# A change to a kernel

A Trainium2 kernel in raw Bass. Each change is traced through the code before it is run; then its result is given, and at the end why.

## The inputs

From the reference program:

~~~python
D_MODEL = 1024
BATCH = 1
SEQ = 512
DEPTH = 2
GRID_W = 64
CTX_LEN = 256
D_MIX = D_MODEL
BRANCH_W = D_MIX // 2
A_HEADS = 8
A_QK = BRANCH_W // (2 * A_HEADS)
A_V = 2 * A_QK
CONV_W = 3
C_HEADS = 8
C_HEAD_DIM = BRANCH_W // C_HEADS
NA_KH = 8
NA_KW = 16
D_GROUPS = 8
D_GROUP_W = BRANCH_W // D_GROUPS
Q_BLOCK = 128
ROPE_BASE = 10000.0
EPS = 1e-6
N_EVEN = (DEPTH + 1) // 2
N_ODD = DEPTH // 2
EVEN_IN = 8 * BRANCH_W
ODD_IN = 6 * BRANCH_W
N_MIXERS = 2
N_ATTN_LAYERS = (DEPTH + 1) // 2
N_SGU_LAYERS = DEPTH // 2
N_HEADS = 16
N_KV_HEADS = 4
HEAD_DIM = 64
Q_PER_KV = N_HEADS // N_KV_HEADS
WINDOW = 128
BLOCK = 128
Q_DIM = N_HEADS * HEAD_DIM
KV_DIM = N_KV_HEADS * HEAD_DIM
QKV_DIM = Q_DIM + 2 * KV_DIM
ALIBI_MAX_BIAS = 8.0
CHUNK = 128
SGU_HALF = 3 * D_MODEL
N_SGU_GROUPS = 8
SGU_GROUP_DIM = SGU_HALF // N_SGU_GROUPS
D_FF = 2816
CONV_WIDTH = 3
_drawn_inputs = setup_inputs
def setup_inputs(seed=0):
    out = dict(first_inputs(seed))
    for name, value in second_inputs(seed + 1).items():
        if name != "x":
            out[name + "_2"] = value
    return out
def setup_inputs(seed=0):
    import zlib
    import numpy as np
    out = dict(_drawn_inputs(seed))
    spreads = {}
    factors = {'lam_a': 8.0,
     'rpb_c': 6.061,
     'sgu_ln_g_2': 4.099,
     'sgu_ln_b_2': 8.0,
     'sgu_b_s_2': 2.931,
     'ffn_conv_b_2': 3.935}
    for name, (base, spread) in spreads.items():
        noise = np.random.default_rng([zlib.crc32(name.encode()), seed]).standard_normal(out[name].shape)
        drawn = base * np.exp(spread * noise) if base else spread * noise
        out[name] = __import__('jax').numpy.asarray(drawn.astype(out[name].dtype))
    for name, factor in factors.items():
        out[name] = (out[name] * factor).astype(out[name].dtype)
    return out
~~~

## The kernel

This version passes the check below. Parts that the changes do not touch are left out, as marked.

~~~python
import math
from contextlib import ExitStack
import numpy as np
import concourse.bass as bass
from concourse import mybir
from concourse.alu_op_type import AluOpType as ALU
ACT = mybir.ActivationFunctionType
AX = mybir.AxisListType.X
F32 = mybir.dt.float32
F32R = mybir.dt.float32r
ds = bass.ds
P = 128
D = 1024
KT = D // P
TX, TC = 512, 256
TA = TX + TC
# ... lines 17 to 54 left out
def build_kernel(nc, dram, out):
    with ExitStack() as ctx:
# ... lines 57 to 67 left out
        mats = sb("mats", [P, 4, P])
        ident, ones, blk = (mats[:, i, :] for i in range(3))
# ... lines 70 to 75 left out
        root = sb("root", [P, 6])
# ... lines 77 to 79 left out
        eps = sb("eps", [P, 1])
# ... lines 81 to 95 left out
        ps = ctx.enter_context(nc.psum_tensor("ps", [P, 8, 512], F32))
# ... lines 97 to 151 left out
        so, sqh = place("so", 25600, [8, TX]), parts("sqh", 25600, [8, TX])
        sql, skl = parts("sql", 8192, [8, TX]), parts("skl", 13312, [4, TX])
        svp = place("svp", 24576, [3, 256])
        ESTK, OSTK, SSTK = ([(FIRST[k] + 1 + i) % RING for i in range(2)] for k in ("out0", "out1", "wo"))
        est0 = nc.alloc_sbuf_tensor_at("est0", [P, 2, TA], F32R, offset=temp_at)
        esb0 = nc.alloc_sbuf_tensor_at("esb0", [P, 2, TA], F32R, offset=late_at)
        esb1 = nc.alloc_sbuf_tensor_at("esb1", [P, TA], F32R, offset=wave_at)
        esb3 = parts("esb3", A0 + 15360 + 3 * TA, [TA])
        def stack(b, a):
            at = slice(a * TA, a * TA + TA)
            return (whi[:, ESTK[b], at].bitcast(F32R), wlo[:, ESTK[b], at].bitcast(F32R),
                    esb0[:, a, :] if b == 0 else (esb1, esb3)[a][:, :])
        def staged(hp):
            return (est0[:, 0, :], est0[:, 1, :]) if hp == 0 else (eql[:, hp - 1, :], ekl[:, hp - 1, :])
        squares_at = {"mixpre0": 20480, "ffnpre0": 26624, "mixpre1": 8192, "ffnpre1": 26624}
        squares = {k: place(f"squares_{k}", at, [KT, TX]) for k, at in squares_at.items()}
        sq = [temp[:, i * TA:(i + 1) * TA] for i in range(2)]
        acc = temp[:, 2 * TA:3 * TA]
        gu = [temp[:, i * 1024:(i + 1) * 1024].rearrange("p (j n) -> p j n", j=2) for i in range(2)]
        tap = [place(f"tap{i}", 19456 + i * 512, [TX])[:, :] for i in range(2)]
        gel = place("gel", 31744, [TX])[:, :]
        rx, rc, sums = ps[:, 7, :], ps[:, 6, TC:2 * TC], ps[:, 6, 48:54]
        rc0 = ps[:, 2, 0:TC]
        banks_flat = ps[:, :, :].rearrange("p b n -> p (b n)")
        halves_tile, halves_rx = banks_flat[:, 2304:2816], banks_flat[:, 3328:3840]
        half_sums = ps[:, 7, 448:452]
        xsums, csums = ps[:, 6, 48:52], ps[:, 6, 52:54]
        ug = [temp[:, i * 1024:(i + 1) * 1024].rearrange("p (j n) -> p j n", j=2) for i in range(2)]
        raw_loaded = [sem(f"raw_loaded{i}") for i in range(RING)]
        split_done = sem("split_done")
        panel_done = sem("panel_done")
        params_in, consts_in, out_done = sem("params_in"), sem("consts_in"), sem("out_done")
        x_in, ctx_in = [sem(f"x_in{i}") for i in range(2)], sem("ctx_in")
        dve_order, act_order = sem("dve_order"), sem("act_order")
        mod_rows, mod_cols = sem("mod_rows"), sem("mod_cols")
        wide_done = sem("wide_tile_done")
        cond_ready = sem("cond_ready")
        mod_ready = sem("mod_ready")
        NORMS = ["pre0", "post0", "pre1", "post1", "mixpre0", "mixpost0", "ffnpre0", "ffnpost0",
                 "mixpre1", "mixpost1", "ffnpre1"]
        HALVED = ["post1", "mixpost0", "ffnpost0", "mixpost1"]
        AHEAD_OF = {"post1": "mixpre0", "mixpost0": "ffnpre0", "ffnpost0": "mixpre1", "mixpost1": "ffnpre1"}
        SPREAD_PRE = list(AHEAD_OF.values())
        WHOLE = [k for k in NORMS if k not in HALVED]
        MM_AT = {k: 2 * i for i, k in enumerate(WHOLE)}
        HALF_AT = {k: 4 * i for i, k in enumerate(HALVED)}
        SQ_AT = {k: sum(KT + (j in HALVED) for j in NORMS[:i]) for i, k in enumerate(NORMS)}
        BY_TILE = {"pre1": 0}
        ADDS = KT - 2
        TREE = 4
        ADDED = {k: 0 if k == "pre1" else KT - 1 if k == "pre0" else TREE if "pre" in k else ADDS for k in NORMS}
        CTX_SQ, CTX_ADD = KT, KT - 1
        ADD_AT = {k: sum(ADDED[j] for j in NORMS[:i]) for i, k in enumerate(NORMS)}
        n_sq = sem("norm_squares")
        n_acc = sem("norm_added")
        n_mm = sem("norm_summed")
        n_rt = sem("norm_root")
        n_tile = sem("norm_tile_summed")
        h_mm, h_rt, h_tile = sem("half_norm_summed"), sem("half_norm_root"), sem("half_tile_done")
        c_sq, c_acc, c_mm, c_rt = (sem(n) for n in ("ctx_squares", "ctx_added", "ctx_summed", "ctx_root"))
        c_full = sem("ctx_pre1_full")
        c_hi, c_ok = sem("ctx_pre1_hi"), sem("ctx_norms_done")
        C_AT = {"post0": 0, "pre1": KT}
        rx_copied = sem("root_copied")
        out_half = sem("out_last_half")
        cast_ahead = sem("second_panel_cast")
        n_full = {k: sem(f"{k}_full") for k in ("pre0", "pre1")}
        n_hi = {k: sem(f"{k}_hi") for k in NORMS if "pre" in k}
        n_ok = {k: sem(f"{k}_done") for k in NORMS if "pre" in k}
        n_post = sem("post_norm_done")
        POSTS = [k for k in NORMS if "post" in k]
        LEFT, RIGHT = slice(0, 256), slice(256, 512)
        PARTS = [(kt, at) for at in (LEFT, RIGHT) for kt in range(3)] + [(kt, slice(0, TX)) for kt in range(3, KT)]
        JOINED = {k: len(PARTS) - KT if k in HALVED else 0 for k in POSTS}
        POST = {k: sum(KT + JOINED[j] for j in POSTS[:i]) for i, k in enumerate(POSTS)}
        e_free, zed, cb_in, sg_in, b_free = (sem(n) for n in ("e_free", "z_made", "cb_copied",
                                                              "gate_b_made", "b_made"))
        b_read = sem("b_banks_read")
        rot_done = sem("rope_done")
        mod_in, mod1_in, mod_used, late_in = ([sem(f"mod_in{i}") for i in range(6)], sem("mod1_in"),
                                                sem("mod_used"), sem("late_in"))
        ea = {k: sem(f"even_{k}") for k in ("scores", "negmax", "exp", "probs", "transposed",
                                            "stack", "bank_shared", "copied", "pv", "out", "hi", "lo", "sq", "sums", "var", "root",
                                            "inverse", "spread", "normed", "mixed", "lam", "lam_exp")}
        oa = {k: sem(f"odd_{k}") for k in ("scores", "negmax", "exp", "transposed", "bank_shared",
                                           "copied", "copied_dve", "pv", "out", "hi", "lo", "bias_in", "bias",
                                           "inverse", "spread", "normed", "mixed_hi", "mixed_d", "mixed")}
        o_free = sem("odd_free")
        fo = {k: sem(f"fourier_{k}") for k in ("const", "folded", "half", "copied", "full", "out")}
        y_free = sem("out_panels_free")
        Y_AT = {"out0": 0, "out1": 4, "wo": 9, "ffn0_out": 14, "sgu_out": 22, "ffn1_out": 30}
        v_free = sem("v_copied")
        alibi_ready, dist_in = sem("alibi_ready"), sem("dist_in")
        sa = {k: sem(f"swa_{k}") for k in ("scores", "negmax", "exp", "transposed", "copied", "copied_dve", "pv", "out",
                                           "hi", "lo", "k_hi", "k_lo", "v_prev", "inverse", "spread", "scaled",
                                           "mixed_hi", "mixed")}
# ... lines 248 to 251 left out
        sg = {k: sem(f"sgu_{k}") for k in ("v", "moments", "root", "normed", "gelu", "gated",
# ... lines 253 to 274 left out
        def _(sp):
            sp.dma_start(pc[:], dram["params"]).then_inc(params_in, 16)
            sp.dma_start(mats[:], dram["mats"]).then_inc(params_in, 16)
# ... lines 278 to 352 left out
        def _(pe):
# ... lines 354 to 389 left out
            def joined_pair(n, hi, lo, parts_made, post):
                pe.wait_ge(split_done, n + 2)
                for part, (kt, at) in enumerate(PARTS):
                    pe.wait_ge(parts_made, part + 1)
                    for i in range(2):
                        for j in range(2):
                            last = mm3(ps[:, 2 * i + j, at], w(n + i, 0, kt, at=j * P), w(n + i, 1, kt, at=j * P),
                                       hi[:, kt, at], lo[:, kt, at], part == 0, kt == KT - 1, skip_group_check=True)
# ... lines 398 to 410 left out
            def third_panel(n, key):
                pe.wait_ge(split_done, n + 1)
                for j in range(2):
                    for kt in range(KT):
                        if (j, kt) == (1, 0):
                            pre_sums(key)
                        elif (j, kt) == (1, 5):
                            spread(key, range(4))
# ... lines 419 to 427 left out
            def token_panel(n, bank, tiles, hi, lo):
                pe.wait_ge(split_done, n + 1)
                for t in range(tiles):
# ... lines 431 to 474 left out
            def column_sums(tile, tiles, first, last):
                for t in tiles:
                    done = pe.matmul(ps[:, 6, 48 + t:49 + t], tile[:, t * P:(t + 1) * P], ones[:, 0:1],
                                     start=first and t == tiles[0], stop=last, skip_group_check=True)
                return done
            def last_out_panel(n, bank, hi, lo, norm, kts=range(KT)):
                pe.wait_ge(split_done, n + 1)
                for i, kt in enumerate(kts):
                    last = x_part(n, bank, 0, kt, hi, lo, i == 0, i == KT - 1)
                last.then_inc(out_half, 1)
                def part(i, at):
                    return mm3(halves_tile[:, at], w(n, 0, kts[i], at=P), w(n, 1, kts[i], at=P),
                               hi[:, kts[i], at], lo[:, kts[i], at], i == 0, i == KT - 1)
                last_tile_in_halves(part, KT, norm).then_inc(panel_done, 1)
            def last_tile_in_halves(part, kts, norm):
                for i in range(kts):
                    last = part(i, LEFT)
                last.then_inc(h_tile, 1)
                half_acc_sums(norm, 0)
                for i in range(kts):
                    if i == 3:
                        half_last_sums(norm, 0)
                    elif i == 6:
                        half_spread(norm, 0)
                        half_acc_sums(norm, 1)
                    last = part(i, RIGHT)
                return last
            def half_column_sums(tile, half, first, last):
                for t in range(2 * half, 2 * half + 2):
                    done = pe.matmul(half_sums[:, t:t + 1], tile[:, t * P:(t + 1) * P], ones[:, 0:1],
                                     start=first and t % 2 == 0, stop=last, skip_group_check=True)
                return done
            def half_acc_sums(key, half):
                if half == 0:
                    pe.wait_ge(n_acc, ADD_AT[key] + ADDS)
                half_column_sums(acc, half, True, False)
            def half_last_sums(key, half):
                pe.wait_ge(n_sq, SQ_AT[key] + KT + half)
                half_column_sums(sq[1], half, False, True).then_inc(h_mm, 1)
            def half_spread(key, half):
                pe.wait_ge(h_rt, HALF_AT[key] + 2 * half + 2)
                for t in range(2 * half, 2 * half + 2):
                    last = pe.matmul(halves_rx[:, t * P:(t + 1) * P], root[:, t:t + 1].broadcast_to([P, P]), ident,
                                     start=True, stop=True)
                last.then_inc(h_mm, 1)
            def sums_by_tile(key, tiles):
                for kt in range(KT):
                    pe.wait_ge(n_sq, SQ_AT[key] + kt + 1)
# ... lines 523 to 528 stand in the diff
                column_sums(acc, range(4), True, False)
            def last_sums(key):
                pe.wait_ge(n_sq, SQ_AT[key] + KT)
                column_sums(sq[1], range(4), False, True).then_inc(n_mm, 1)
            def pre_sums(key, tiles=range(4)):
                pe.wait_ge(n_acc, ADD_AT[key] + (KT - 1 if key == "pre0" else TREE))
                if key == "pre0":
                    pe.wait_ge(c_acc, CTX_ADD)
                column_sums(acc, tiles, True, True).then_inc(n_mm, 1)
            def spread(key, tiles):
                pe.wait_ge(n_rt, MM_AT[key] + 2)
                for t in tiles:
                    o = rx[:, t * P:(t + 1) * P] if t < 4 else rc0[:, (t - 4) * P:(t - 3) * P]
                    last = pe.matmul(o, root[:, t:t + 1].broadcast_to([P, P]), ident, start=True, stop=True)
                last.then_inc(n_mm, 1)
            def ctx_sums(i):
                pe.wait_ge(c_acc, CTX_ADD + ADDS * (i + 1))
                column_sums(acc, range(4, 6), True, False)
                pe.wait_ge(c_sq, CTX_SQ + KT * (i + 1))
                column_sums(sq[1], range(4, 6), False, True).then_inc(c_mm, 1)
            def ctx_spread(i):
                pe.wait_ge(c_rt, 2 * i + 2)
                for t in range(2):
                    last = pe.matmul(rc[:, t * P:(t + 1) * P], root[:, 4 + t:5 + t].broadcast_to([P, P]), ident,
                                     start=True, stop=True)
                last.then_inc(c_mm, 1)
            def transposed(o, in_):
                return pe.transpose(o, in_, ident)
            def warm_array(times):
                for _ in range(times):
                    pe.matmul(ps[:, 7, :], ident, mats.rearrange("p m n -> p (m n)"), start=True, stop=True)
            def first_panel(kts):
                for kt in kts:
                    pe.wait_ge(n_ok["pre0"], kt + 1)
                    x_part(0, 0, 0, kt, h1hi, h1lo, kt == 0, kt == KT - 1)
                    ctx_part(0, 4, 0, kt, h1hi, h1lo, kt == 0, kt == KT - 1)
                    x_part(0, 1, 1, kt, h1hi, h1lo, kt == 0, kt == KT - 1)
            pe.wait_ge(params_in, 32)
            warm_array(13)
            pe.wait_ge(cond_ready, 2)
            pre_sums("pre0", range(6))
            for g in range(4):
                mod_panel(0, 2 * g)
                if g == 2:
                    pe.wait_ge(mod_ready, 1)
# ... lines 574 to 577 left out
                if g == 0:
                    spread("pre0", range(6))
# ... lines 580 to 679 left out
            def head_sums(t, sums):
                pe.wait_ge(ea["sq"], t + 1)
                for c in range(6):
                    last = pe.matmul(sums[:, 2 * c:2 * c + 2], esq[:, t, c * P:(c + 1) * P],
                                     blk[:, 0:P:64], start=True, stop=True)
                last.then_inc(ea["sums"], 1)
# ... lines 686 to 706 left out
            def head_spread(t):
# ... lines 708 to 712 left out
                last.then_inc(ea["spread"], 1)
            p0 = FIRST["out0"]
            kts0 = (4, 5, 6, 7, 0, 1, 2, 3)
            def out0_part(k, i):
# ... lines 717 to 720 left out
                for j in range(2):
                    x_part(p0 + k, 2 * k + j, j, kt, h1hi, h1lo, i == 0, i == KT - 1)
                    last = ctx_part(p0 + k, 4 + k, j, kt, h1hi, h1lo, i == 0 and j == 0, i == KT - 1,
                                    skip_group_check=True)
                if i == KT - 1:
                    last.then_inc(panel_done, 1)
            pe.wait_ge(ea["exp"], 96)
            out0_part(0, 0)
            head_sums(3, head_sums_at(3))
            out0_part(0, 1)
            out0_part(0, 2)
            pe.wait_ge(ea["out"], 8)
            head_spread(0)
            out0_part(0, 3)
            out0_part(1, 0)
            for t in range(1, 4):
                head_spread(t)
                out0_part(1, t)
            for i in range(4, KT):
                out0_part(0, i)
                out0_part(1, i)
            def out_projection(phase, norm, hi, lo, parts_made, kts=range(KT)):
                p0 = FIRST[phase]
                for k in range(4):
                    s = k % 2
                    if k >= 2:
                        pe.wait_ge(y_free, Y_AT[phase] + k - 1)
                        pe.wait_ge(n_sq, SQ_AT[norm] + 2 * (k - 1))
                    if k == 0:
                        paced_panel(p0, (0, 1), None, hi, lo, parts_made, kts)
                    elif k < 3:
                        feature_panel(p0 + k, (2 * s, 2 * s + 1), None, hi, lo, kts)
                    else:
                        last_out_panel(p0 + k, 3, hi, lo, norm, kts)
            pe.wait_ge(y_free, Y_AT["out0"] + 1)
            pe.wait_ge(n_sq, SQ_AT["post0"] + 2)
            pe.wait_ge(c_sq, CTX_SQ + 2)
            feature_panel(p0 + 2, (0, 1), 4, h1hi, h1lo, kts0)
            pe.wait_ge(y_free, Y_AT["out0"] + 2)
            pe.wait_ge(n_sq, SQ_AT["post0"] + 4)
            pe.wait_ge(c_sq, CTX_SQ + 4)
            pe.wait_ge(split_done, p0 + 4)
            for j in range(2):
                for i, kt in enumerate(kts0):
                    last = x_part(p0 + 3, 2 + j, j, kt, h1hi, h1lo, i == 0, i == KT - 1)
            last.then_inc(out_half, 1)
            for i, kt in enumerate(kts0):
                ctx_part(p0 + 3, 5, 0, kt, h1hi, h1lo, i == 0, i == KT - 1)
# ... lines 769 to 777 stand in the diff
            sums_by_tile("pre1", range(4))
            spread("pre1", range(4))
            pe.wait_ge(c_rt, 1)
            mod_panel(1, 11)
            p0 = FIRST["odd"]
            paced_pair(p0, h1hi, h1lo, n_ok["pre1"])
            mod_columns(1, 10)
            mod_columns(1, 11)
            ctx_spread(0)
            feature_panel(p0 + 2, (4, 5), None, h1hi, h1lo)
            pe.wait_ge(o_free, 1)
            feature_panel(p0 + 3, (0, 1), None, h1hi, h1lo)
            ctx_sums(1)
            pe.wait_ge(o_free, 2)
            feature_panel(p0 + 4, (2, 3), None, h1hi, h1lo, between=lambda: ctx_spread(1))
            pe.wait_ge(o_free, 3)
            feature_panel(p0 + 5, (4, 5), None, h1hi, h1lo)
            pe.wait_ge(o_free, 5)
            pe.wait_ge(c_ok, C_AT["pre1"] + KT)
            feature_panel(p0 + 6, (0, 1), 2, h1hi, h1lo)
            pe.wait_ge(o_free, 6)
            feature_panel(p0 + 7, (4, 5), 3, h1hi, h1lo)
            pe.wait_ge(split_done, p0 + 9)
            for t in range(6):
                if t in (0, 3):
                    pe.wait_ge(o_free, 7 + t // 3)
                last = wide_tile(p0 + 8, 0, OV_BANK[t], t, h1hi, h1lo)
            last.then_inc(panel_done, 1)
            wide_second_half(p0 + 9, OV_BANK, h1hi, h1lo)
            feature_panel(p0 + 10, (6, 7), None, h1hi, h1lo)
            pe.wait_ge(fo["folded"], 4)
            pe.wait_ge(o_free, 10)
            for t in range(2):
                for f in range(4):
                    for c in range(2):
                        at = f % 2 * 256 + c * P
                        last = pe.matmul(ps[:, 2 + 2 * t + f // 2, at:at + P],
                                         fold[:, f, c * 256 + t * P:c * 256 + t * P + P],
                                         small[:, c * P:c * P + P], start=True, stop=True)
                    if f % 2:
                        last.then_inc(fo["half"], 1)
            feature_panel(p0 + 11, (0, 1), None, h1hi, h1lo)
            pe.wait_ge(fo["copied"], 1)
            for f in range(4):
                last = pe.matmul(ps[0:1, 2, f * P:f * P + P], oud[:, f, 256:257], small[:, 0:P], start=True, stop=True)
# ... lines 823 to 889 left out
            def odd_spread(hp):
                pe.wait_ge(oa["inverse"], hp + 1)
                b = (0, 1, 2, 0)[hp]
                for t in range(4):
                    for a in range(2):
                        at = 32 + 8 * hp + 2 * t + a
                        last = pe.matmul(ps[64 * a:64 * a + 64, b, t * P:t * P + P],
                                         stat[:, at:at + 1].broadcast_to([P, 64]), ident, start=True, stop=True)
                last.then_inc(oa["spread"], 1)
# ... lines 899 to 989 left out
            def swa_spread(u):
# ... lines 991 to 993 left out
                for j in range(2):
                    for half in range(2):
                        at = 32 + 4 * (u % 4) + 2 * half + j
                        to = u % 2 * 256 + j * P
                        last = pe.matmul(ps[64 * half:64 * half + 64, 7, to:to + P],
                                         stat[:, at:at + 1].broadcast_to([P, 64]), ident, start=True, stop=True)
                last.then_inc(sa["spread"], 1)
# ... lines 1001 to 1097 left out
            spread("mixpre1", range(4))
# ... lines 1099 to 1112 left out
            for g in range(SG_GROUPS):
                last = pe.matmul(ps[:, 2 + g // 4, g % 4 * P:g % 4 * P + P], ones, wst[:, g, :], start=True, stop=True)
# ... lines 1115 to 1125 left out
                if k == 1:
                    pe.wait_ge(sg["rows_copied"], 2)
                if k >= 2:
                    pe.wait_ge(u_scaled, k - 1)
                feature_panel(p0 + k, (2 * s, 2 * s + 1), None, h2hi, h2lo)
                if k == 1:
                    pe.wait_ge(sg["normed"], 4)
                    pe.wait_ge(sg["v"], 24)
                    mixed_tokens(0)
                if k >= 2:
                    pe.wait_ge(sg["gated"], 2 * (k - 1))
                if k:
                    mixed_tokens(k)
            long_out("sgu_out", "mixpost1", ST // 2, sg["gated"])
            ffn(1)
        @block.scalar
        def _(act):
            order = [0, 0]
            def step(ins):
                order[1] += 1
                ins.then_inc(act_order, 1)
                act.wait_ge(act_order, order[0] + order[1])
            def tell(ins, done, value):
                ins.then_inc(done, 1)
                act.wait_ge(done, value)
            def copy(o, in_, func=ACT.Identity, **kw):
                return act.activation(o, in_, func, **kw)
            def square(key, kt, src, at=slice(0, TX), **kw):
                if key in BY_TILE:
                    if kt >= 2:
                        act.wait_ge(n_tile, (KT - 1) * BY_TILE[key] + kt - 1)
                elif kt >= 2:
                    act.wait_ge(n_acc, ADD_AT[key] + max(1, kt - 2))
                if kt < 2 and key != "pre0":
                    before = NORMS[NORMS.index(key) - 1]
                    if before in HALVED:
                        act.wait_ge(h_mm, HALF_AT[before] + 3)
                    else:
                        act.wait_ge(n_mm, MM_AT[before] + 1)
                copy(sq[kt % 2][:, at], src, ACT.Square, **kw).then_inc(n_sq, 1)
            def ctx_square(i, kt, src):
                if kt >= 2:
                    act.wait_ge(c_acc, CTX_ADD + ADDS * i + max(1, kt - 2))
                elif i:
                    act.wait_ge(c_mm, 1)
                copy(sq[kt % 2][:, TX:TA], src, ACT.Square).then_inc(c_sq, 1)
            def norm_root(key, tiles=range(4)):
                act.wait_ge(n_mm, MM_AT[key] + 1)
                tell(copy(root[:, tiles[0]:tiles[-1] + 1], sums[:, tiles[0]:tiles[-1] + 1], ACT.Sqrt, bias=eps[:, 0:1],
                          scale=1.0 / D), n_rt, MM_AT[key] + 1)
            def half_root(key, half):
                act.wait_ge(h_mm, HALF_AT[key] + 2 * half + 1)
                tell(copy(root[:, 2 * half:2 * half + 2], half_sums[:, 2 * half:2 * half + 2], ACT.Sqrt, bias=eps[:, 0:1],
                          scale=1.0 / D), h_rt, HALF_AT[key] + 2 * half + 1)
            def ctx_root(i):
                act.wait_ge(c_mm, 2 * i + 1)
                tell(copy(root[:, 4:6], csums, ACT.Sqrt, bias=eps[:, 0:1], scale=1.0 / D), c_rt, 2 * i + 1)
            def hi_parts(key, hi, layer):
                for kt in range(KT):
                    full = sq[kt % 2]
                    act.wait_ge(n_full[key], kt + 1)
                    copy(hi[:, kt, 0:TX], full[:, 0:TX], bias=modc[layer][:, kt, 0:1]).then_inc(n_hi[key], 1)
            def cast_part(n, half):
                slot, at = n % RING, slice(1024 * half, 1024 * half + 1024)
                act.wait_ge(raw_loaded[slot], 16 * (n // RING + 1))
                copy(whi[:, slot, at].bitcast(F32R), raw[:, slot, at]).then_inc(cast_ahead, 1)
            def halves_to_scaled(post, tile_bias, last_panel, keep_tile, hi_first, gain, cast):
                key = AHEAD_OF[post]
                def hi(part):
                    kt, at = PARTS[part]
                    act.wait_ge(n_post, POST[post] + part + 1)
                    copy(h2hi[:, kt, at], x[:, kt, at], scale=gain(kt)).then_inc(n_hi[key], 1)
                def full_square(kt):
                    copy(squares[key][:, kt, :], x[:, kt, :], ACT.Square).then_inc(n_sq, 1)
                act.wait_ge(h_tile, HALVED.index(post) + 1)
                square(post, KT - 1, halves_tile[:, LEFT], LEFT, **tile_bias)
                half_root(post, 0)
                if hi_first:
                    hi(0)
                act.wait_ge(panel_done, last_panel + 1)
                square(post, KT - 1, halves_tile[:, RIGHT], RIGHT, **tile_bias)
                if not hi_first:
                    hi(0)
                half_root(post, 1)
                hi(1)
                keep_tile().then_inc(y_free, 1)
                hi(2)
                for part in range(3, len(PARTS)):
                    hi(part)
                    full_square(PARTS[part][0])
                    if PARTS[part][0] in (3, 4):
                        cast_part(cast, PARTS[part][0] - 3)
                norm_root(key)
            def root_copy(key, count):
                act.wait_ge(n_mm, MM_AT[key] + 2)
                tell(copy(rxs[:], rx), rx_copied, count)
            def mod_row(layer, k):
                n = 12 * layer + k
                act.wait_ge(mod_used, n + 1)
                if n >= 2:
                    act.wait_ge(mod_cols, n - 1)
                copy(mod_row_buffer(layer, k), mod_bank(layer, k)).then_inc(mod_rows, 1)
# ... lines 1228 to 1232 left out
            act.preload_act_table(ACT.Sqrt)
# ... lines 1234 to 1238 left out
            for kt in range(KT):
                if kt >= 2:
                    act.wait_ge(c_acc, max(1, kt - 2))
                copy(sq[kt % 2][:, TX:TA], cx[:, kt, :], ACT.Square).then_inc(c_sq, 1)
            norm_root("pre0", range(6))
            mod_row(0, 0)
            mod_row(0, 1)
            for kt in range(KT):
                full = sq[kt % 2]
                act.wait_ge(n_full["pre0"], 2 * (kt + 1))
                copy(h1hi[:, kt, TX:TA], full[:, TX:TA], bias=modc[0][:, kt, 1:2]).then_inc(n_hi["pre0"], 1)
                copy(h1hi[:, kt, 0:TX], full[:, 0:TX], bias=modc[0][:, kt, 0:1]).then_inc(n_hi["pre0"], 1)
                if kt < 6:
                    mod_row(0, kt + 2)
# ... lines 1253 to 1259 left out
            for e in range(8):
                s = e % 2
                if e == 4:
                    mod_row(1, MOD1_AFTER.index(e))
# ... lines 1264 to 1281 left out
                if e == 1:
                    for k in range(8, 12):
                        mod_row(0, k)
                if e in MOD1_AFTER:
                    mod_row(1, MOD1_AFTER.index(e))
# ... lines 1287 to 1291 left out
            for j in range(4):
# ... lines 1293 to 1296 left out
                if e in MOD1_AFTER:
                    mod_row(1, MOD1_AFTER.index(e))
# ... lines 1299 to 1308 left out
                if e + 1 in MOD1_AFTER:
                    mod_row(1, MOD1_AFTER.index(e + 1))
            act.wait_ge(ea["lam"], 1)
            tell(copy(lam4[:, 0:2], lam4[:, 0:2], ACT.Exp), ea["lam_exp"], 1)
            def even_exp(u, m):
# ... lines 1314 to 1321 left out
                act.activation(prob[u % 3][:, m, 0:n], flat[:, at:at + n], ACT.Exp,
                               bias=stat[:, 2 * (u % 4) + m:2 * (u % 4) + m + 1],
# ... lines 1324 to 1332 left out
            def even_square(hp):
                copy(esq[:, hp, :], eot[:, hp, :], ACT.Square).then_inc(ea["sq"], 1)
# ... lines 1335 to 1354 left out
                    even_square(hp - 1)
                elif (t, a) == (5, 0):
                    even_out(hp, 0)
            even_copy(last_unit, 1)
            act.preload_act_table(ACT.Sqrt)
            even_out(3, 1)
            even_square(3)
            act.wait_ge(ea["var"], 4)
            tell(copy(stat[:, 32:80], stat[:, 32:80], ACT.Sqrt, scale=1.0 / 64), ea["root"], 1)
            def out_copy(phase, norm, dst, gain, bias=None, banks=(0, 2, 0, 3)):
                act.preload_act_table(ACT.Sqrt)
                for k in range(3):
                    n, b = FIRST[phase] + k, banks[k]
                    for j in range(2):
                        act.wait_ge(panel_done, n + 1)
                        kw = dict(bias=par(bias, 2 * k + j)) if bias else {}
                        square(norm, 2 * k + j, ps[:, b + j, :], **kw)
                    if bias:
                        step(copy(dst[:, 2 * k, 0:TX], ps[:, b, :], bias=par(bias, 2 * k)))
                        last = copy(dst[:, 2 * k + 1, 0:TX], ps[:, b + 1, :], bias=par(bias, 2 * k + 1))
                    else:
                        last = copy(dst[:, 2 * k:2 * k + 2, 0:TX], ps[:, b:b + 2, :])
                    last.then_inc(y_free, 1)
                b = banks[3]
                kw = [dict(bias=par(bias, t)) if bias else {} for t in (6, 7)]
                act.wait_ge(out_half, 2 if phase == "out1" else 3)
                square(norm, 6, ps[:, b, :], **kw[0])
                copy(dst[:, 6, 0:TX], ps[:, b, :], **kw[0]).then_inc(y_free, 1)
                halves_to_scaled(norm, kw[1], FIRST[phase] + 3,
                                 lambda: copy(dst[:, 7, 0:TX], halves_tile, **kw[1]), False, gain,
                                 FIRST["qkv" if phase == "out1" else "ffn0_in"] + 2)
            for k in range(4):
                n, s = FIRST["out0"] + k, k % 2
                if k < 3:
                    act.wait_ge(panel_done, n + 1)
                else:
                    act.wait_ge(out_half, 1)
                for j in range(2):
                    square("post0", 2 * k + j, ps[:, 2 * s + j, :])
                if k == 3:
                    copy(y1[:, 6:8, 0:TX], ps[:, 2:4, :]).then_inc(y_free, 1)
                    norm_root("post0")
                    act.wait_ge(panel_done, n + 1)
                for j in range(2):
                    ctx_square(0, 2 * k + j, ps[:, 4 + s, j * TC:(j + 1) * TC])
# ... lines 1400 to 1408 stand in the diff
            hi_parts("pre1", h1hi, 1)
            mod_row(1, 11)
            def odd_out(k):
                b, s = k // 2, k % 2
                if b < 4 or b == 5:
                    act.wait_ge(panel_done, FIRST["odd"] + k + 1)
                if b == 4:
                    for t in range(3 * s, 3 * s + 3):
                        if t < 5:
                            act.wait_ge(wide_done, 6 + t)
                        else:
                            act.wait_ge(panel_done, FIRST["odd"] + 10)
                        last = copy(ov[:, t, :], ps[:, OV_BANK[t], :])
                        if t % 3 < 2:
                            step(last)
                else:
                    at = ((0, 2), (4, 0), (2, 4), (0, 4), None, (6, 0))[b][s]
                    dst = (oq, ogn, oud, ok, None, ogd)[b][:, 2 * s:2 * s + 2, :]
                    func = ACT.Silu if b in (1, 5) else ACT.Identity
                    if b == 3:
                        step(copy(dst[:, :, TX:TA], ps[:, 2 + s, :].rearrange("p (j n) -> p j n", j=2)))
                    last = copy(dst[:, :, 0:TX], ps[:, at:at + 2, :], func, scale=-0.125 if b == 0 else 1.0)
                tell(last, o_free, k + 1)
            odd_out(0)
            odd_out(1)
            for kt in range(KT):
                act.wait_ge(c_ok, C_AT["post0"] + kt + 1)
                ctx_square(1, kt, cx[:, kt, :])
            odd_out(2)
            ctx_root(1)
            odd_out(3)
            for kt in range(KT):
                act.wait_ge(c_full, kt + 1)
                copy(h1hi[:, kt, TX:TA], sq[kt % 2][:, TX:TA], bias=modc[1][:, kt, 1:2]).then_inc(c_hi, 1)
            def load_bias(hp):
                if hp:
                    act.wait_ge(oa["bias_in"], 16 * hp)
                if hp >= 2:
                    act.wait_ge(oa["negmax"], 8 * (hp - 1))
                act.dma_start(bias_t[hp % 2], dram["rpb"][2 * hp:2 * hp + 2, :, :, :].rearrange("a p r n -> p a r n"))\
                    .then_inc(oa["bias_in"], 16)
            def odd_hi(hp):
                slot, at = OSTK[hp // 2], hp % 2 * TA
                act.wait_ge(panel_done, FIRST["odd"] + 11 + hp // 2)
                copy(whi[:, slot, at:at + TX].bitcast(F32R), oq[:, hp, :]).then_inc(oa["hi"], 1)
# ... lines 1454 to 1476 left out
            def odd_exp(p, a):
# ... lines 1478 to 1482 left out
                act.activation(oprob[p % 3][:, a, :], flat[:, a * TA:a * TA + TA], ACT.Exp, scale=-1.0,
                               bias=stat[:, at:at + 1], accum_out=stat[:, 32 + 2 * p + a:33 + 2 * p + a])\
# ... lines 1485 to 1512 left out
            for k in range(4):
                act.wait_ge(q_scaled, k + 1)
                for j in range(2 * k, 2 * k + 2):
                    copy(sqh[:, j, :], sq8[:, j, :], bias=par("b_qkv", j)).then_inc(sa["hi"], 1)
            act.wait_ge(q_scaled, 5)
            for j in range(2):
                step(copy(sk2[:, j, :], sk2[:, j, :], bias=bq8[:, j:j + 1], scale=-0.125))
# ... lines 1520 to 1523 left out
            def swa_exp(u):
# ... lines 1525 to 1528 left out
                for q in range(4):
                    act.wait_ge(sa["negmax"], 5 * u + 3 + q // 2 * 2)
                    act.activation(
                        sprob[u % 4][:, q, k0:256],
                        ps[:, 2 * (u % 2) + q // 2, q % 2 * 256 + k0:q % 2 * 256 + 256], ACT.Exp, scale=-1.0,
                        bias=stat[:, o + q:o + q + 1], accum_out=stat[:, 16 + o + q:17 + o + q])\
# ... lines 1535 to 1562 left out
            def ffn(layer):
# ... lines 1564 to 1566 left out
                for n in range(FT):
# ... lines 1568 to 1571 left out
                    tell(copy(tap[s], gu[s][:, 0, :], scale=par("cw2", c0 + n), bias=par("cb", c0 + n)),
# ... lines 1573 to 1594 left out
            def final_roots():
                act.preload_act_table(ACT.Sqrt)
                for t in range(4):
# ... lines 1598 to 1601 left out
                    copy(stat[:, 4 + t:5 + t], stat[:, t:t + 1], ACT.Sqrt, bias=eps[:, 0:1], scale=1.0 / D)\
                        .then_inc(n_rt, 1)
            def long_copy(phase, norm, gain, cast):
                p0 = FIRST[phase]
                act.preload_act_table(ACT.Sqrt)
# ... lines 1607 to 1616 left out
            for g in range(6):
                for t in range(4):
# ... lines 1619 to 1622 left out
                    copy(vtok[:, 4 * g:4 * g + 4, t, :],
                         ps[:, 4 * (g % 2) + t, :].rearrange("p (d n) -> p d n", d=4),
                         ACT.Gelu_apprx_tanh, scale=root[:, t:t + 1]).then_inc(sg["v"], 1)
# ... lines 1626 to 1629 left out
            tell(copy(stat[:, 8:12], stat[:, 4:8], ACT.Sqrt, bias=eps[:, 0:1]), sg["root"], 1)
# ... lines 1631 to 1637 left out
        def _(dve):
# ... lines 1639 to 1643 left out
            def tell(ins, done, value):
                ins.then_inc(done, 1)
                dve.wait_ge(done, value)
# ... lines 1647 to 1662 left out
            def add_square(key, kt):
                dve.wait_ge(n_sq, SQ_AT[key] + kt + 1)
                a, b = (sq[0], sq[1]) if kt == 1 else (acc, sq[kt % 2])
                tell(dve.tensor_tensor(acc[:, 0:TX], a[:, 0:TX], b[:, 0:TX], ALU.add), n_acc, ADD_AT[key] + kt)
            def add_ctx_square(i, kt):
                dve.wait_ge(c_sq, CTX_SQ + KT * i + kt + 1)
                a, b = (sq[0], sq[1]) if kt == 1 else (acc, sq[kt % 2])
# ... lines 1670 to 1674 left out
            def norm_inverse(key, tiles=4):
                dve.wait_ge(n_rt, MM_AT[key] + 1)
                tell(dve.reciprocal(root[:, 0:tiles], root[:, 0:tiles]), n_rt, MM_AT[key] + 2)
            def half_inverse(key, half):
                at = slice(2 * half, 2 * half + 2)
                dve.wait_ge(h_rt, HALF_AT[key] + 2 * half + 1)
                tell(dve.reciprocal(root[:, at], root[:, at]), h_rt, HALF_AT[key] + 2 * half + 2)
# ... lines 1682 to 1687 left out
            def ctx_inverse(i):
                dve.wait_ge(c_rt, 2 * i + 1)
                tell(dve.reciprocal(root[:, 4:6], root[:, 4:6]), c_rt, 2 * i + 2)
            def pre_norm(key, hi, lo, mul, shift):
                dve.wait_ge(n_mm, MM_AT[key] + 2)
                def low(kt):
                    full = sq[kt % 2]
# ... lines 1695 to 1698 left out
                for kt in range(KT):
                    full = sq[kt % 2]
# ... lines 1701 to 1708 left out
            def ctx_pre_norm(hi, lo, mul, shift):
                dve.wait_ge(c_mm, 4)
                def low(kt):
                    dve.wait_ge(c_hi, kt + 1)
                    dve.scalar_tensor_tensor(out=lo[:, kt, TX:TA], in0=sq[kt % 2][:, TX:TA], scalar=shift(kt),
                                             in1=hi[:, kt, TX:TA].bitcast(F32), op0=ALU.add, op1=ALU.subtract)\
                        .then_inc(c_ok, 1)
                for kt in range(KT):
                    if kt >= 2:
                        dve.wait_ge(c_ok, C_AT["pre1"] + kt - 1)
                    dve.scalar_tensor_tensor(out=sq[kt % 2][:, TX:TA], in0=cx[:, kt, :], scalar=mul(kt), in1=rc,
# ... lines 1720 to 1770 left out
            step(dve.memset(eps[:], EPS))
# ... lines 1772 to 1778 left out
            for kt in range(1, KT):
                dve.wait_ge(c_sq, kt + 1)
                a, b = (sq[0], sq[1]) if kt == 1 else (acc, sq[kt % 2])
# ... lines 1782 to 1810 left out
            def first_low(kt):
                full = sq[kt % 2]
# ... lines 1813 to 1818 left out
            for g in range(4):
# ... lines 1820 to 1822 left out
                for kt in range(2 * g, 2 * g + 2):
                    full = sq[kt % 2]
# ... lines 1825 to 1838 left out
            def rope(n):
                side, j = ROPE[n]
                src, tmp = (eq, ek)[side][:, j, 0:TX], acc[:, 0:TX]
                dve.wait_ge(e_free, 2 * side + j // 2 + 1)
                step(dve.stream_shuffle(tmp, src, [lane ^ 8 for lane in range(32)]))
                step(dve.tensor_tensor(tmp, tmp, wave[:, 1, :], ALU.mult))
                step(dve.tensor_tensor(src, src, wave[:, 0, :], ALU.mult))
                tell(dve.tensor_tensor(src, src, tmp, ALU.add), rot_done, n + 1)
# ... lines 1847 to 1904 left out
            def head_variance(t):
                heads = stat[:, 32 + 12 * t:44 + 12 * t]
                step(dve.scalar_tensor_tensor(out=heads, in0=heads, scalar=64 * EPS, in1=heads, op0=ALU.mult, op1=ALU.mult))
                dve.wait_ge(ea["sums"], t + 1)
# ... lines 1909 to 1938 left out
            dve.wait_ge(ea["root"], 1)
# ... lines 1940 to 1944 left out
            for t in range(4):
                if t >= 2:
                    gated_head(t)
                dve.wait_ge(ea["spread"], t + 1)
# ... lines 1949 to 1953 left out
            for k in range(4):
                split_at(p0 + k + 2)
                for kt in ((), (1,), (2, 3), (4, 5))[k]:
                    add_square("post0", kt)
                    add_ctx_square(0, kt)
            add_square("post0", 6)
            norm_inverse("post0")
            dve.wait_ge(y_free, Y_AT["out0"] + 4)
            dve.wait_ge(n_mm, MM_AT["post0"] + 2)
            for kt in range(KT):
                normed("post0", y1, kt, lambda kt: gmul[:, kt, 0:1])
# ... lines 1965 to 1974 left out
            for kt in range(KT):
                step(dve.scalar_tensor_tensor(out=y1c[:, kt, :], in0=y1c[:, kt, :], scalar=gmul[:, kt, 1:2],
                                              in1=rc, op0=ALU.mult, op1=ALU.mult))
                tell(dve.tensor_tensor(cx[:, kt, :], cx[:, kt, :], y1c[:, kt, :], ALU.add), c_ok, C_AT["post0"] + kt + 1)
# ... lines 1979 to 2017 left out
            def odd_max(p):
# ... lines 2019 to 2021 left out
                if t == 0:
                    dve.wait_ge(oa["bias"], hp + 1)
# ... lines 2024 to 2041 left out
            def odd_normed(hp):
                dve.wait_ge(oa["spread"], hp + 1)
# ... lines 2044 to 2129 left out
            def swa_scaled(u):
# ... lines 2131 to 2133 left out
                dve.wait_ge(sa["spread"], u + 1)
# ... lines 2135 to 2143 left out
            for t in range(4):
                dve.scalar_tensor_tensor(out=sv[:, t, :], in0=ps[:, 4 + t // 2, t % 2 * 256:t % 2 * 256 + 256],
                                         scalar=root[:, t:t + 1], in1=par("b_v", 0, 256), op0=ALU.mult, op1=ALU.add)\
# ... lines 2147 to 2222 left out
            dve.wait_ge(sg["root"], 1)
# ... lines 2224 to 2276 left out
        def _(pool):
# ... lines 2278 to 2285 left out
            def masked_bias(hp):
                pool.wait_ge(oa["bias_in"], 16 * (hp + 1))
                v = bias_t[hp % 2].rearrange("p a r n -> p (a r) n")
                pool.tensor_tensor(v, mask64[:].unsqueeze(1).broadcast_to([P, 30, 64]), v, ALU.subtract)\
                    .then_inc(oa["bias"], 1)
                pool.wait_ge(oa["bias"], hp + 1)
# ... lines 2292 to 2309 left out
def _constants():
# ... lines 2311 to 2314 left out
    mats = np.stack([eye, np.ones((P, P), f), blk, eye], 1)
# ... lines 2316 to 2344 left out
    return dict(mats=mats, wave=wave, dft64=dft64.reshape(P, 256), dft512=dft512, mask64=mask64,
# ... lines 2346 to 2422 left out
~~~

## The check

Each version is built for the chip and then run in the instruction-level simulator with its race detector on. The run must end, and the outputs must be finite and agree with the reference within bounds. A version can fail by a data race, a semaphore race, a deadlock, NaN or inf, wrong values, a read of memory that it has not written, or a refusal by the build. The simulator fills memory that was never written with NaN and refuses most reads of bytes that still belong to an earlier tile.

## Change 1, to the kernel above

~~~diff
--- before.py
+++ after.py
@@ -523,6 +523,8 @@
                     last = column_sums(sq[kt % 2], tiles, kt == 0, kt == KT - 1)
                     if kt < KT - 1:
                         last.then_inc(n_tile, 1)
+                        pe.matmul(ps[:, 0, 0:2 * P], ident, mats[:, 0:2, :].rearrange("p m n -> p (m n)"),
+                                  start=True, stop=True)
                 last.then_inc(n_mm, 1)
             def acc_sums(key):
                 pe.wait_ge(n_acc, ADD_AT[key] + ADDS)
@@ -769,9 +771,10 @@
             acc_sums("post0")
             last_sums("post0")
             for i, kt in enumerate(kts0):
+                if i == 4:
+                    spread("post0", range(4))
                 last = ctx_part(p0 + 3, 5, 1, kt, h1hi, h1lo, i == 0, i == KT - 1)
             last.then_inc(panel_done, 1)
-            spread("post0", range(4))
             pe.wait_ge(y_free, Y_AT["out0"] + 3)
             mod_panel(1, 10)
             ctx_sums(0)
@@ -1400,9 +1403,10 @@
                 step(copy(y1c[:, 2 * k:2 * k + 2, :], ps[:, 4 + s, :].rearrange("p (j n) -> p j n", j=2)))
                 if k < 3:
                     copy(y1[:, 2 * k:2 * k + 2, 0:TX], ps[:, 2 * s:2 * s + 2, :]).then_inc(y_free, 1)
-            ctx_root(0)
-            mod_row(1, 10)
             for kt in range(KT):
+                if kt == 2:
+                    ctx_root(0)
+                    mod_row(1, 10)
                 act.wait_ge(n_post, POST["post0"] + kt + 1)
                 square("pre1", kt, x[:, kt, :])
             norm_root("pre1")
~~~

### Trace

1. Hunks in order.
 - `sums_by_tile` gains, for kt 0..6, a matmul of `ident` by `mats[:, 0:2, :]` into `ps[:, 0, 0:256]` (bank 0).
 - `spread("post0", range(4))` (bank 7, waits `n_rt`, increments `n_mm`) moves from after the last ctx panel into its loop at i == 4.
 - On the scalar engine, `ctx_root(0)` (reads `csums`, increments `c_rt`) and `mod_row(1, 10)` move from before the `pre1` squares to after squares 0 and 1.

2. Is the added matmul legal and free of readers? Its operands are SBUF tiles loaded under `params_in`. Its 256 fp32 columns fit one bank, and `warm_array` uses the same form with 512. Bank 0 last held out0 panel k = 2. The scalar engine squares it, then copies `ps[:, 0:2, :]` with `y_free` reaching `Y_AT["out0"] + 3`, and PE waits for that count before `mod_panel(1, 10)`. The next user, `paced_pair`, is also PE, whose matmuls complete in order per the Trainium skill's PSUM page. `n_tile` stays on `column_sums`. The body of `mod_bank` is left out, so its bank is not settled here.

3. Does the earlier spread deadlock? `n_rt` +2 needs `norm_root("post0")` and `norm_inverse("post0")`. On the scalar engine `norm_root` stands before `act.wait_ge(panel_done, n + 1)`, so it does not need the panel that PE is inside. On the vector engine `norm_inverse` follows `add_square("post0", 6)`, which `acc_sums` already awaited before this loop. Counts on `n_mm` are unchanged: `last_sums` gives +1, the spread +2. The spread writes bank 7 and the open ctx group is in bank 5, so `start=True` clears nothing of that group. `normed` still waits for `y_free` +4. This move holds.

4. Do the moved scalar instructions deadlock? Square 0 needs `n_post` +1 from `normed`, and square 1 needs +2; both also need `n_mm` +1. These rest on the spread, which precedes `ctx_sums(0)`. `ctx_root(0)` then needs `c_mm` >= 1 from `ctx_sums(0)`, whose last ctx squares were issued earlier. Square 2 needs `n_tile` 1, which PE supplies after square 0. The vector lines 1965-1974, where `ctx_inverse(0)` may stand, are left out; the printed lines show no cycle.

5. What ordered the reads of bank 6? `sums, csums` lie in `ps[:, 6, 48:54]`: `csums` is columns 52:54, and the `pre1` sums go to columns 48:52. Before the change the scalar order was `ctx_root(0)`, `mod_row`, square 0. Its `tell` waits on `c_rt`, so the read of `csums` was complete before square 0 incremented `n_sq`, and PE's first `pre1` column sum waits on that `n_sq`. The chain was closed.

6. Does another wait replace it? The scalar order is now square 0, square 1, `ctx_root(0)`. PE runs `ctx_sums(0)`, incrementing `c_mm` to 1, then waits `n_sq` >= SQ_AT + 1 and runs four matmuls into bank 6 for kt = 0. Then come the bank-0 matmul, `n_sq` >= SQ_AT + 2, and four more for kt = 1. Both counts come from squares issued before `ctx_root(0)`. PE's next wait on `c_rt` is `pe.wait_ge(c_rt, 1)` after the whole `pre1` spread, and `ctx_root(0)` waits only for `c_mm` 1. Thus the scalar read of bank 6 and eight PE writes to it have no order. For kt = 2, `n_sq` +3 comes from square 2, after `ctx_root`, so the window covers kt 0 and 1.

7. Do disjoint columns save it? The Trainium skill's PSUM page says that a TensorE write and a ScalarE read of one bank and quadrant collide even at disjoint columns, and tells authors to guard by bank and quadrant. Both accesses span all 128 partitions. The overlap is likely: squares 0 and 1 can finish while PE is still in the ctx panel or `mod_panel(1, 10)`, after which `c_mm` releases the read just as PE starts writing bank 6. `start=True` clears only bits, so `csums` data would survive logically.

8. Other effects of the move: `root[:, 4:6]` is separate from columns 0:4, and `mod_columns(1, 10)` still comes much later on PE.

9. Weighing: the spread move and the bank-0 matmuls hold on the printed lines. The certain fault is the lost order between `ctx_root(0)` and the first `pre1` column sums in bank 6. A PSUM bank conflict is expected to be reported first.

Verdict before the run: it fails with a data race (chance of passing: 17 in 100).

### Result

The version failed with a data race.

~~~text
PsumBankConflict: PSUM bank conflict (core 0): Activation READ(ps) and the earlier PE WRITE(ps) both use PSUM bank 6, partitions 0-31, and nothing orders them: the earlier instruction is PE instruction #2961 and engine Activation is only synchronized with PE instructions through #2957.
Prior Instruction I-3984 :  PE Matmult out=[dt.float32@ps_set+3123:[[4096, 128], [1, 1]]] in=[dt.float32@mats_set+128:[[512, 128], [1, 1]], dt.float32@temp_set+384:[[2304, 128], [1, 128]]] start_tensor_calc=False stop_tensor_calc=False tile_size=(128, 128) tile_position=(0, 0)  update:S[norm_tile_summed]++1
Current Instruction I-13422 : ACT Activation wait:S[ctx_summed]>=1 out=[dt.float32@root_set+4:[[6, 128], [1, 2]]] in=[dt.float32@ps_set+3124:[[4096, 128], [1, 2]], dt.float32@eps_set:[[1, 128], [1, 1]], 0.0009765625, 0] func=ActivationFunctionType.Sqrt  update:S[ctx_root]++1
~~~

## Trying a fix

Step 6 found this: the Activation read at `ps_set+3124` is `ctx_root(0)` on `csums`, the PE write at 3123 a `pre1` column sum, both in bank 6. PE must wait for the read; `mod_rows` 23 also covers `mod_row(1, 10)`.

~~~diff
--- before.py
+++ after.py
@@ -779,4 +779,5 @@
             mod_panel(1, 10)
             ctx_sums(0)
+            pe.wait_ge(mod_rows, 23)
             sums_by_tile("pre1", range(4))
             spread("pre1", range(4))
~~~

`mod_row(1, 10)` is row n = 22, so its increment makes 23 and follows the completed `ctx_root(0)`. Both reads then precede the bank 6 sums and the added bank 0 matmuls. ACT needs only `n_post`, `ctx_sums(0)` and `mod_panel(1, 10)` beforehand, none behind this wait, so no cycle shows. The risk is the count: left-out lines must issue the rows once each in order, which the `mod_used` and `mod_cols` counts suggest. Chance of passing: 85 in 100.

The patched version passed the check.

The run confirms that the wait closes the reported conflict in the simulator; the patched version was not run on a chip. It cures the fault and keeps all three hunks, but PE's first column sums can no longer overlap `ctx_root(0)` and `mod_row(1, 10)`. The count 23 was a guess at left-out lines. "ACT needs only" is false: it also waits for `n_mm` and `mod_cols`. An earlier `pe.wait_ge(c_rt, 1)` would cover bank 6 alone.

## Why change 1 failed

The rule comes from the message, and the Trainium skill's PSUM page states it for the chip: two engines on one bank and quadrant must be ordered, even at disjoint columns. Before the change `n_sq` was raised only after `ctx_root(0)` had completed, so PE's wait on it also covered that read. A chip could go wrong where the accesses overlap: that page reports `PSUM_COLLISION` and mostly wrong data for such a reader.

The trace in hindsight. The forecast was right. Steps 5 and 6 decided it: step 5 found the lost chain through `n_sq`, and step 6 found no substitute before square 2. Step 7 supplied the bank rule; its "The overlap is likely" is an estimate of timing that the result does not measure. One clause of step 7 is false: squares 0 and 1 cannot finish while PE is still in the ctx panel, because the scalar engine passes `act.wait_ge(panel_done, n + 1)` for that panel before its last ctx squares, and the `pre1` squares follow those. The verdict does not rest on that clause. Step 2 left the bank of `mod_panel(1, 10)` open, and its next user of bank 0, `paced_pair`, rests on a body not printed. Step 4 rested on unseen vector lines. The patched version keeps the moved spread, the bank-0 matmuls and the late `ctx_root(0)`, and it passes the simulator. It also orders `mod_row(1, 10)` before the bank-0 matmuls, so the run does not show whether they needed that order.

To carry over. When a PSUM read is moved later on its engine, check whether a semaphore raised by an instruction it now follows lets another engine access the same bank and quadrant, at whatever columns, and look for another wait that covers the read.
